# A change to a kernel

A Trainium2 kernel in raw Bass. Each change is traced through the code before it is run; then its result is given, and at the end why.

## The inputs

From the reference program:

~~~python
D_MODEL = 1024
BATCH = 1
SEQ = 256
DEPTH = 2
N_EVEN = (DEPTH + 1) // 2
N_ODD = DEPTH // 2
D_FF = 2816
N_MOD = 9
EPS = 1e-6
ATT_HEADS = 4
ATT_QK_DIM = 64
ATT_V_DIM = 2 * ATT_QK_DIM
QK_COLS = ATT_HEADS * 2 * ATT_QK_DIM
ATT_WIDTH = ATT_HEADS * ATT_V_DIM
Q_BLOCK = 128
POOL_WINDOWS = (2, 4, 8, 16)
POOL_GROUPS = len(POOL_WINDOWS)
POOL_WIDTH = D_MODEL // 2
POOL_GROUP_DIM = POOL_WIDTH // POOL_GROUPS
AB_IN_WIDTH = 2 * QK_COLS + ATT_WIDTH + POOL_WIDTH
MIX_WIDTH = ATT_WIDTH + POOL_WIDTH
CONV_WIDTH = D_MODEL
CONV_K = 3
DN_HEADS = 4
DN_HEAD_DIM = 128
DN_KEY_DIM = DN_HEADS * DN_HEAD_DIM
DN_VAL_DIM = DN_HEADS * DN_HEAD_DIM
DN_CONV = 4
DN_CHUNK = 64
CV_CHANNELS = 512
CV_KERNEL = 31
MLA_HEADS = 4
MLA_Q_LORA = 384
MLA_KV_LORA = 256
MLA_NOPE = 128
MLA_ROPE = 64
MLA_V = 128
ATTN_BLOCK = 128
ROPE_THETA = 10000.0
N_BRANCHES = 3
DEEPNORM_ALPHA = (2 * DEPTH) ** 0.25
DEEPNORM_BETA = (8 * DEPTH) ** -0.25
NORM_EPS = 1e-5
D_IN = sum(IN_SIZES)
def setup_inputs(seed=0):
    out = dict(first_inputs(seed))
    for name, value in second_inputs(seed + 1).items():
        if name != "x":
            out[name + "_2"] = value
    return out
def setup_inputs(seed=0):
    import zlib
    import numpy as np
    out = dict(_drawn_inputs(seed))
    spreads = {}
    factors = {'qk_norm_g': 3.956,
     'lambda_q1': 8.0,
     'lambda_q2': 2.885,
     'subln_g': 2.708,
     'b_gate_2': 8.0,
     'dn_a_log_2': 4.011,
     'dn_dt_bias_2': 3.927,
     'dn_norm_w_2': 8.0,
     'cv_glu_b_2': 8.0,
     'cv_dw_b_2': 8.0,
     'cv_ln_g_2': 8.0,
     'cv_ln_b_2': 8.0,
     'cv_b_pw2_2': 8.0,
     'mla_q_norm_w_2': 8.0,
     'mla_w_uq_2': 2.761,
     'mla_kv_norm_w_2': 8.0}
    for name, (base, spread) in spreads.items():
        noise = np.random.default_rng([zlib.crc32(name.encode()), seed]).standard_normal(out[name].shape)
        drawn = base * np.exp(spread * noise) if base else spread * noise
        out[name] = jnp.asarray(drawn.astype(out[name].dtype))
    for name, factor in factors.items():
        out[name] = (out[name] * factor).astype(out[name].dtype)
    return out
~~~

## The kernel

This version passes the check below. Parts that the changes do not touch are left out, as marked.

~~~python
import math
from contextlib import ExitStack
import concourse.bass as bass
from concourse import mybir
F32 = mybir.dt.float32
F32R = mybir.dt.float32r
BF16 = mybir.dt.bfloat16
I32 = mybir.dt.int32
ALU = mybir.AluOpType
ACT = mybir.ActivationFunctionType
AX = mybir.AxisListType.X
ds = bass.ds
P = 128
T = 256
TT = T // P
D = 1024
KT = D // P
# ... lines 18 to 22 left out
QK_DIM = 64
A_EPS = 1e-6
# ... lines 25 to 43 left out
def block_kernel(nc, a, out):
    keep = ExitStack()
    with keep:
        def sb(name, shape, dt=F32):
            return keep.enter_context(nc.sbuf_tensor(name, shape, dt))
        def sem(name):
            return keep.enter_context(nc.semaphore(name))
# ... lines 51 to 58 left out
        work = sb("work", [P, KT, T])
# ... lines 60 to 64 left out
        ones = sb("ones", [P, P])
        zeros = sb("zeros", [P, 512], BF16)
        diag = sb("diag", [P, 16, P])
        moment = sb("moment", [P, 32])
        rstd = sb("rstd", [P, 32])
        half_neg = sb("half_neg", [P, 32])
# ... lines 71 to 91 left out
        ab = sb("ab", [P, TT, 8])
        gl = sb("gl", [P, 12, 8])
        gcol = sb("gcol", [P, 8])
        def shaped(ap, shape):
            names = " ".join(f"d{i}" for i in range(len(shape)))
            sizes = {f"d{i}": n for i, n in enumerate(shape[:-1])}
            return ap if len(shape) == 1 else ap.rearrange(f"p ({names}) -> p {names}", **sizes)
        def flat(t):
            names = " ".join(f"d{i}" for i in range(len(t.shape) - 1))
            return t[:].rearrange(f"p {names} -> p ({names})") if len(t.shape) > 2 else t[:]
# ... lines 102 to 110 left out
        ada_raw = [flat(masked), flat(probs), flat(out_sb)] + [carve(D) for _ in range(3)]
        ada_acc = carve(6, D)
# ... lines 113 to 121 left out
        norm_col = carve(6, KT)
        gate_col = carve(6, KT)
        half_sel = carve(2)
        qk_gain = carve(2)
        lam_in = carve(4, parts=QK_DIM)
        lam_prod = carve(2, parts=QK_DIM)
        lam = carve(4)
        sub_gain = carve(1)
        carve = Carve()
        qk = carve(8, T)
        v_tok = carve(TT, 512)
        u_in = carve(4, T)
        win = [carve(4, T) for _ in range(2)]
# ... lines 135 to 141 stand in the diff
        qkv = carve(12, T)
        emat = carve(8, P)
        tmat = carve(8, P)
        amat = carve(8, P)
        qk_dec = carve(8, P)
        q_dec = carve(HEADS, P)
        low = carve(5, T)
        k_rope = carve(T, parts=64)
        gate = carve(KT, T)
        stage, sig, ptmp = silu_g, shaped(hid[:], (2, T)), shaped(silu_g[:], (2, T))
        z_act, glu = shaped(flat(masked), (4, T)), shaped(flat(probs), (4, T))
        conv = shaped(flat(diag)[:, 8 * P:16 * P], (4, T))
        carve = Carve(8 * P)
# ... lines 155 to 164 left out
        v_mla = carve(TT, 512)
        q_nope = work[:, 4:8, :]
        q_rope = shaped(flat(out_sb)[0:64, :], (HEADS, T))
        rot_q = shaped(flat(masked)[0:64, :], (HEADS, T))
        rot_k = weights[0:64, :]
        par = flat(out_sb)
# ... lines 171 to 173 left out
        y_rows = shaped(flat(mix_mem)[:, 12288 - 2048:12288], (TT, D))
        level_tmp = weights[:, 0:P]
        count_b = weights[0:64, P:P + 1].bitcast(I32)
        pos_i, angle, turns_f = flat(masked)[0:64, 0:T].bitcast(I32), probs[0:64, 0, 0, :], probs[0:64, 0, 1, :]
        rope_k = probs[0:64, 1, 0, :].bitcast(I32)
        ps = keep.enter_context(nc.psum_tensor("ps", [P, 8, 512], F32))
# ... lines 180 to 188 left out
        params2_in = sem("params2_in")
        lam_exp = sem("lam_exp")
        cv_scaled = sem("cv_scaled")
        x_in = sem("x_in")
        const_ready = sem("const_ready")
        const_dve = sem("const_dve")
        rows_turned = sem("rows_turned")
        cols_ready = sem("cols_ready")
        c_ready = sem("c_ready")
        x_turned = sem("x_turned")
        x_new = sem("x_new")
        squares = sem("squares")
# ... lines 201 to 206 stand in the diff
        gate_read = sem("gate_read")
        acc_ready = sem("acc_ready")
        hid_made = sem("hid_made")
        hid_hi_ready = sem("hid_hi_ready")
        hid_lo_ready = sem("hid_lo_ready")
        evac = sem("evac")
        y_made = sem("y_made")
        y_hi_ready = sem("y_hi_ready")
        y_lo_ready = sem("y_lo_ready")
        at_scores = sem("at_scores")
        at_masked = sem("at_masked")
        at_max = sem("at_max")
# ... lines 219 to 232 left out
        lam_done = sem("lam_done")
        lam_mm = sem("lam_mm")
# ... lines 235 to 307 left out
        def bc(ap, shape):
            return ap.broadcast_to(list(shape))
# ... lines 310 to 319 left out
        def call_n(l, j):
            return 6 + 3 * l + j
# ... lines 322 to 335 left out
        def _(sp):
# ... lines 337 to 372 left out
            def mix_a1():
                w = a["w_in_c"][0]
                for part in (1, 2, 0):
                    load(cols_of(w, part * D), KT)
                base = at.turns
                with sp.Fori(0, 3) as j:
                    at.turns = base + j
                    for part in (1, 2, 0):
                        load(cols_of(w, j * 256 + (part * D + 256)), KT)
# ... lines 382 to 389 left out
            for t in range(TT):
# ... lines 391 to 407 left out
            with sp.Fori(0, 2) as l:
# ... lines 409 to 419 left out
                for b, name in enumerate(("dn_w_o_2", "cv_w_pw2_2", "mla_w_o_2")):
                    for j in range(4):
                        load(cols_of(w_in, C_GATE + D * b + 256 * j), KT)
# ... lines 423 to 429 left out
            for t in range(TT):
                sp.dma_start(out[0, t * P:(t + 1) * P, :], x_out(t)).then_inc(stored, 16)
            sp.wait_ge(stored, 16 * TT)
        @block.gpsimd
        def _(pool):
# ... lines 435 to 438 left out
            def ada_unit(grp, k, j, slot):
                l, m = divmod(GROUPS[grp][0] + j, 9)
                w = a["w_ada"][l].rearrange("(k p) n -> p k n", p=P)
                src = w[:, k:k + 1, D * m:D * m + D] if isinstance(k, int) else w[:, ds(k, 1), D * m:D * m + D]
# ... lines 443 to 446 left out
            g.memset(half_neg[:], -0.5)
# ... lines 448 to 459 left out
                        pool.wait_ge(ada_used, u - ADA_SLOTS + 1)
                    ada_unit(0, k, j, u % ADA_SLOTS)
            for half in range(2):
                for j in range(2):
                    pool.dma_start(qk_gain[64 * half:64 * half + 64, j:j + 1],
                                   a["qk_norm_g"][0, j, :].rearrange("(p o) -> p o", o=1)).then_inc(params2_in, 16)
            for j, name in enumerate(("lambda_q1", "lambda_k1", "lambda_q2", "lambda_k2")):
                pool.dma_start(lam_in[:, j:j + 1], a[name].rearrange("o p -> p o")).then_inc(params2_in, 16)
            pool.dma_start(pool_w[:, :, :], a["pool_w"].rearrange("o g c d -> c (o g) d")).then_inc(params2_in, 16)
            def power(call, n, ready=moments, done=rstd_ready):
                pool.wait_ge(ready, call + 1)
                g.tensor_tensor(rstd[:, 0:n], moment[:, 0:n], half_neg[:, 0:n], ALU.pow).then_inc(done, 1)
# ... lines 472 to 479 stand in the diff
                    g.tensor_tensor(x_lo[:, k, :], whole[:, k, :], x_hi[:, k, :].bitcast(F32), ALU.subtract)\
                        .then_inc(x_lo_ready, 1)
            def ada_group(f):
                grp = group_of(f)
                if grp is None:
                    return
                width, unit0 = GROUPS[grp][1], GROUPS[grp][2]
                pool.wait_ge(ada_used, unit0)
                for j in range(width):
                    ada_unit(grp, 0, j, j)
                with pool.Fori(1, KT) as k:
                    for j in range(width):
                        pool.wait_ge(ada_used, k * width + (unit0 + j - width + 1))
                        ada_unit(grp, k, j, j)
            def windows():
                pool.wait_ge(evac, 8)
                for n, width in enumerate(WINDOWS):
# ... lines 497 to 499 left out
                    g.tensor_tensor(dst[:, n:4, half:T], src[:, n:4, half:T], src[:, n:4, 0:T - half], ALU.add)
# ... lines 501 to 504 left out
                last = g.tensor_tensor(inv_count[:], inv_count[:], u_in[:], ALU.subtract)
# ... lines 506 to 531 left out
            for s in range(LEVELS):
# ... lines 533 to 543 left out
                g.tensor_tensor(levels[:], levels[:], level_tmp, ALU.add)
# ... lines 545 to 555 left out
            g.tensor_tensor(inv_freq[:, 2:3], inv_freq[:, 0:1], inv_freq[:, 1:2], ALU.pow)
            pool.dma_start(pos_i, bc(a["positions_2"], (64, T))).then_inc(rope_in, 16)
# ... lines 558 to 564 left out
            with pool.Fori(0, 2) as l:
# ... lines 566 to 579 left out
                pool.dma_start(head_par[:, 0, :], bc(a["dn_a_log_2"][ds(l, 1), :], (P, 4))).then_inc(lay_small, 16)
                pool.dma_start(head_par[:, 1, :], bc(a["dn_dt_bias_2"][ds(l, 1), :], (P, 4))).then_inc(lay_small, 16)
                norm_power(call_n(l, 0))
# ... lines 583 to 585 left out
                for sh in range(TAPS):
# ... lines 587 to 589 left out
                    for t in (2, 3):
                        wcol = cols3[:, 4 * j + t:4 * j + t + 1]
                        if sh == 0:
                            g.tensor_tensor(conv[:, t, :], glu[:, t, :], bc(wcol, (P, T)), ALU.mult)
                            pool.drain()
                            g.tensor_scalar(conv[:, t, :], conv[:, t, :], cols1[:, CB_DW + t:CB_DW + t + 1], None, ALU.add)
# ... lines 596 to 598 left out
                    if sh:
                        for t in (2, 3):
                            g.tensor_tensor(conv[:, t, sh:T], conv[:, t, sh:T], ptmp[:, t - 2, 0:T - sh], ALU.add)
# ... lines 602 to 610 left out
                norm_power(call_n(l, 1))
                x_lo_parts(call_x(l, 1), x)
                norm_power(call_n(l, 2))
                x_lo_parts(call_x(l, 2), x)
        @block.tensor
        def _(pe):
# ... lines 617 to 623 left out
            def split_mm(dst, wh, wl, vh, vl, start, stop_):
                pe.matmul(dst, wh, vh, start=start, stop=False, skip_group_check=True)
                pe.matmul(dst, wh, vl, start=False, stop=False, skip_group_check=True)
                return pe.matmul(dst, wl, vh, start=False, stop=stop_, skip_group_check=True)
            def cols_chunk(bank, vh, vl, kt=KT, n=256, waits=None, order=None, first=0):
                s = take()
                h = w_hi[s][:, 0:kt * n].rearrange("p (k n) -> p k n", k=kt)
                lw = w_lo[s][:, 0:kt * n].rearrange("p (k n) -> p k n", k=kt)
                order = order or list(range(kt))
                for m in range(n // P):
                    dst = ps[:, bank + m // 2, T * (m % 2):T * (m % 2) + T]
                    for i, k in enumerate(order):
                        if m == 0 and waits is not None:
                            waits(i)
                        last = split_mm(dst, h[:, k, m * P:m * P + P], lw[:, k, m * P:m * P + P],
                                        vh[:, first + k, :], vl[:, first + k, :], i == 0, i == kt - 1)
                used(last)
            def x_waits(call):
                return lambda k: pe.wait_ge(x_lo_ready, call * 8 + (k + 1))
# ... lines 643 to 655 stand in the diff
            def down_chunk(call, i, last_pair=False, norm_n=None, with_mean=False):
                s = take()
                pe.wait_ge(hid_lo_ready, call * PAIRS + i + 1)
                h = w_hi[s][:].rearrange("p (k n) -> p k n", k=2)
                lw = w_lo[s][:].rearrange("p (k n) -> p k n", k=2)
                for m in range(KT):
                    for k in range(2):
                        last = split_mm(acc(m), h[:, k, m * P:m * P + P], lw[:, k, m * P:m * P + P],
                                        hid_hi[:, k, :], hid_lo[:, k, :], False, False)
                    if last_pair and m in (1, 3, 5):
                        last.then_inc(acc_ready, 1)
                    if norm_n is not None and m in (3, 5):
                        norm_stats(norm_n, with_mean, (m - 3, m - 2))
                used(last)
            def ffn(f, call, norm_n, with_mean=False, before_last=None):
# ... lines 671 to 686 left out
                down_chunk(f, PAIRS - 1, True, norm_n, with_mean)
            def mod_sums(grp):
                width, unit0 = GROUPS[grp][1], GROUPS[grp][2]
                pe.wait_ge(ada_used, unit0 + 8 * width)
                for j in range(width):
                    for t in range(KT):
                        last = pe.matmul(ps[:, 1, j * KT + t:j * KT + t + 1], ada_acc[:, j, t * P:t * P + P],
                                         ones[:, 0:1], start=True, stop=True)
                last.then_inc(mod_summed, 1)
            def head_sums(tiles, src, bank, ready, value):
                pe.wait_ge(ready, value)
                for i in range(tiles):
                    for t in range(TT):
                        c = i * TT + t
                        last = pe.matmul(ps[:, bank, c:c + 1], src[:, i, t * P:t * P + P], ones[:, 0:1],
                                         start=True, stop=True)
                last.then_inc(hd_stats, 1)
            def head_rows(call, n, bank):
                pe.wait_ge(hd_diag, call + 1)
                for i in range(0, n, 4):
                    w = min(4, n - i)
                    last = pe.matmul(ps[:, bank + i // 4, 0:w * P], ones[:], diag[:, i:i + w, :], start=True, stop=True)
# ... lines 709 to 733 left out
                    values(it)
            pe.wait_ge(const_ready, 1)
            pe.wait_ge(const_dve, 1)
            pe.wait_ge(params_in, 6 * 16)
            pe.transpose(ps[:, 0, 0:85], a_rows[:], ident[0:85, 0:85])
            pe.transpose(ps[:, 0, 128:200], b_rows[:, 0, :], ident[0:72, 0:72])
            pe.transpose(ps[:, 0, 256:328], b_rows[:, 1, :], ident[0:72, 0:72]).then_inc(rows_turned, 1)
            pe.wait_ge(x_in, 16 * TT)
            for m in range(KT):
                for t in range(TT):
                    last = pe.transpose(acc(m)[:, t * P:t * P + P], x_rows[:, t, m * P:m * P + P], ident[:])
                last.then_inc(x_turned, 1)
# ... lines 746 to 753 stand in the diff
                    if j >= 3:
                        pe.wait_ge(evac, j - 2)
                    if j in (4, 5):
                        s = take()
                        h = w_hi[s][:].rearrange("p (k n) -> p k n", k=KT)
                        lw = w_lo[s][:].rearrange("p (k n) -> p k n", k=KT)
                        for t in range(TT):
                            dst = ps[:, bank, T * t:T * t + T]
                            for k in range(KT):
                                xs = slice(t * P, t * P + P)
                                last = split_mm(dst, x_hi[:, k, xs], x_lo[:, k, xs], h[:, k, :], lw[:, k, :],
                                                k == 0, k == KT - 1)
# ... lines 766 to 768 left out
                    if j == 5:
                        pe.wait_ge(evac, 4)
                        for i in range(8):
                            for t in range(TT):
                                c = (i * TT + t) * 2
# ... lines 774 to 783 left out
                def score(h, b, bank):
                    for j in range(2):
                        part = slice(64 * j, 64 * j + 64)
# ... lines 787 to 803 left out
            def mix_a1():
# ... lines 805 to 812 left out
                        pe.wait_ge(y_made, j + 2)
                    cols_chunk(2, x_hi, x_lo)
                turn(0, True)
                base = at.turns
                with pe.Fori(1, 4) as j:
                    at.turns = base + j - 1
                    turn(j, False)
                    at.n -= 3
                at.turns = base
                at.n += 9
                for j in range(4):
                    cols_chunk(4 + j, y_hi, y_lo,
                               waits=(lambda i: pe.wait_ge(y_lo_ready, 4 + i // 2 + 1)) if j == 0 else None)
# ... lines 826 to 843 stand in the diff
            assert at.n == A_CHUNKS
            def mix_b(l):
                x_c = call_x(l, 0)
                evac0 = call_e(l, 0)
                def proj(g, n=256, waits=None):
                    if g >= 3:
                        pe.wait_ge(evac, evac0 + (g - 2))
                    cols_chunk(g % 3, x_hi, x_lo, n=n, waits=waits)
                pe.wait_ge(lay_small, l * 64 + 64)
                for g in range(3):
                    proj(g, waits=x_waits(x_c) if g == 0 else None)
                for t in range(TT):
                    for k in range(KT):
# ... lines 857 to 874 left out
                for i in range(8):
                    pe.matmul(ps[:, 4 + i // 4, (i % 4) * P:(i % 4) * P + P], diag[:, i, :], tri[:], start=True, stop=True)
                for i in range(8):
                    last = pe.matmul(ps[:, 6 + i // 4, (i % 4) * P:(i % 4) * P + P], diag[:, 8 + i, :], ident[:],
# ... lines 879 to 963 left out
                for i in range(4):
                    for t in range(TT):
                        pe.matmul(ps[:, 3, t:t + 1], work[:, 4 + i, t * P:t * P + P], ones[:, 0:1],
                                  start=(i == 0 and t == 0), stop=(i == 3), skip_group_check=True)
                        last = pe.matmul(ps[:, 3, 2 + t:3 + t], conv[:, i, t * P:t * P + P], ones[:, 0:1],
                                         start=False, stop=(i == 3), skip_group_check=True)
# ... lines 970 to 974 left out
                for i in range(5):
                    for t in range(TT):
                        c = t if i < 3 else 2 + t
                        last = pe.matmul(ps[:, 3, c:c + 1], work[:, i, t * P:t * P + P], ones[:, 0:1],
                                         start=(i == 0 and t == 0), stop=(i in (2, 4)), skip_group_check=True)
# ... lines 980 to 1002 left out
                for t in range(TT):
# ... lines 1004 to 1020 left out
                for j in range(4):
                    cols_chunk(4 + j, y_hi, y_lo,
                               waits=(lambda i: pe.wait_ge(y_lo_ready, call_y(l, 6) + i // 2 + 1)) if j == 0 else None)
                    if j:
                        norm_stats(call_n(l, 1), True, (2 * j - 2, 2 * j - 1))
            with pe.Fori(0, 2) as l:
                at.turns = l * LAYER_TURNS
                at.n = B0
                def turn_params():
                    pe.wait_ge(lay_rows, l * (17 * 16) + 17 * 16)
                    pe.transpose(ps[:, 2, 0:106], rows1[:], ident[0:106, 0:106])
                    pe.transpose(ps[:, 2, 128:176], rows2[:], ident[0:48, 0:48])
                    pe.transpose(ps[:, 2, 256:380], rows3[:], ident[0:124, 0:124]).then_inc(lay_turned, 1)
# ... lines 1034 to 1045 stand in the diff
                    last = pe.transpose(ps[:, 4 + 2 * t + m // 4, (m % 4) * P:(m % 4) * P + P],
                                        x[:, m, t * P:t * P + P], ident[:])
                    if m % 4 == 3:
                        last.then_inc(out_turned, 1)
        @block.scalar
        def _(act):
            f = nc.scalar.activation
            at = Place()
            limit = [A_CHUNKS]
            def convert():
                s, n = at.slot(), chunk_cols(at.n)
                act.wait_ge(landed[s], 16 * (at.turn() + 1))
                if at.n >= RING:
# ... lines 1059 to 1072 left out
            def norm_out(n, shift, dst, gain=lambda k: 1.0):
                for k in range(KT):
                    act.wait_ge(scaled, n * 8 + (k + 1))
# ... lines 1076 to 1112 left out
            def exps(it, item0, heads, scale):
# ... lines 1114 to 1117 left out
                for j in range(heads):
                    last = f(probs[:, it % 2, j, 0:n], masked[:, it % 2, j, 0:n], ACT.Exp,
# ... lines 1120 to 1172 left out
                    ahead(n + 6)
                    y_round(4, 2 + j + 1, work, j)
                    if j == 2:
                        act.wait_ge(rope_conv, 1)
                        f(sin_t[:], angle, ACT.Sin)
                        f(cos_t[:], angle, ACT.Sin, scale=0.5).then_inc(rope_sin, 1)
            sq(0, 0)
            act.wait_ge(mod_ready, 1)
            ahead(3)
            norm_out(0, shift_of(0), work)
            ffn(0, 0)
            sq(1, 1)
# ... lines 1185 to 1191 stand in the diff
            ahead(A_FFN[1] + 3)
            norm_out(2, shift_of(2), work)
            ffn(A_FFN[1], 1)
            sq(3, 3)
            act.wait_ge(mod_ready, 3)
            norm_out(3, shift_of(3), work)
            ffn(A_FFN[2], 2)
            sq(4, 4)
            act.wait_ge(mod_ready, 4)
            norm_out(4, shift_of(4), work)
            ahead(A_MIX[1] + 3)
            mix_a1(A_MIX[1])
# ... lines 1204 to 1210 left out
            def mix_b(l):
# ... lines 1212 to 1235 left out
                for g in range(6):
# ... lines 1237 to 1245 left out
                    if g == 3:
                        act.wait_ge(ab_mm, l + 1)
                        f(ab[:], ps[:, 3, 0:16].rearrange("p (t n) -> p t n", t=TT), ACT.Copy).then_inc(ab_copied, 1)
                        act.wait_ge(kr_mm, l + 1)
                        f(k_rope[:], ps[0:64, 4, 0:T], ACT.Copy).then_inc(ab_copied, 1)
                    if g == 4:
                        act.wait_ge(ab_in, l + 1)
                        f(gl[:, 2, :], gl[:, 1, :], ACT.Exp)
                        f(gl[:, 3, :].rearrange("p (t h) -> p t h", t=TT), ab[:, :, 4:8], ACT.Exp, scale=-1.0)
                        f(gl[:, 4, 0:4], head_par[:, 0, :], ACT.Exp).then_inc(ab_exp, 1)
# ... lines 1256 to 1272 left out
                f(emat[:], emat[:], ACT.Exp)
                f(gl[:, 8, 0:4], gcol[:, 4:8], ACT.Exp)
                f(gl[:, 8, 4:8], gl[:, 11, 0:4], ACT.Exp)
                f(q_dec[:], ps[:, 5, :].rearrange("p (h n) -> p h n", h=HEADS), ACT.Exp)
# ... lines 1277 to 1333 left out
            with act.Fori(0, 2) as l:
# ... lines 1335 to 1339 left out
                sq(call_n(l, 0), call_x(l, 0))
                act.wait_ge(lay_cols, l + 1)
                norm_out(call_n(l, 0), col(LN_B[0]), x, col(LN_G[0]))
                ahead(B_MIX + 3)
                mix_b(l)
                sq(call_n(l, 1), call_x(l, 1), B_MIX + 35)
                ahead(B_FFN[1] + 3)
                norm_out(call_n(l, 1), col(LN_B[1]), x, col(LN_G[1]))
                ffn(B_FFN[1], l * 2 + 5)
                sq(call_n(l, 2), call_x(l, 2))
                norm_out(call_n(l, 2), col(LN_B[2]), x, col(LN_G[2]))
# ... lines 1351 to 1354 left out
        def _(dve):
# ... lines 1356 to 1358 left out
            def convert():
                s, n = at.slot(), chunk_cols(at.n)
                dve.wait_ge(hi_ready, at.count() + 1)
                v.tensor_tensor(w_lo[s][:, 0:n], raw[s][:, 0:n], w_hi[s][:, 0:n].bitcast(F32), ALU.subtract)\
# ... lines 1363 to 1369 left out
            def lo_of(dst, whole, hi):
                return v.tensor_tensor(dst, whole, hi.bitcast(F32), ALU.subtract)
            def make_diag(n, done):
                v.tensor_tensor(diag[:, 0:n, :], bc(ident[:].unsqueeze(1), (P, n, P)),
                                bc(rstd[:, 0:n].unsqueeze(2), (P, n, P)), ALU.mult).then_inc(done, 1)
            def mean_moments(bank, n, eps, done):
                v.tensor_scalar(small[:, 0:4], ps[:, bank, 0:4], 1.0 / n, None, ALU.mult)
                dve.drain()
                v.tensor_tensor(small[:, 4:6], small[:, 2:4], small[:, 2:4], ALU.mult)
                dve.drain()
                v.tensor_tensor(small[:, 6:8], small[:, 0:2], small[:, 4:6], ALU.subtract)
                dve.drain()
                v.tensor_scalar(moment[:, 0:2], small[:, 6:8], 0.0, eps, ALU.max, ALU.add).then_inc(done, 1)
            def mean_scales():
                v.scalar_tensor_tensor(out=rstd[:, 2:4], in0=small[:, 2:4], scalar=-1.0, in1=rstd[:, 0:2],
                                       op0=ALU.mult, op1=ALU.mult)
# ... lines 1386 to 1418 stand in the diff
                    v.scalar_tensor_tensor(out=x[:, m, :], in0=acc(m), scalar=gate_col[:, n, m:m + 1], in1=x[:, m, :],
                                           op0=ALU.mult, op1=ALU.add).then_inc(x_new, 1)
            def residual_b(scale, call, last):
                for m in range(KT):
                    acc_done(call, m, last)
                    v.scalar_tensor_tensor(out=x[:, m, :], in0=x[:, m, :], scalar=scale, in1=acc(m),
                                           op0=ALU.mult, op1=ALU.add).then_inc(x_new, 1)
            def residual_chunks(b, how):
                for c in range(4):
                    ahead(b + c + 3)
                    chunk_done(b + c)
                    for m in (2 * c, 2 * c + 1):
                        how(m)
                ahead(b + 7)
            def ada_steps(grp, k, js):
# ... lines 1434 to 1436 left out
                for j in js:
# ... lines 1438 to 1446 left out
                    else:
                        v.scalar_tensor_tensor(out=ada_acc[:, j, :], in0=ada_raw[slot], scalar=ck,
                                               in1=ada_acc[:, j, :], op0=ALU.mult, op1=ALU.add).then_inc(ada_used, 1)
            def mod_finish(grp):
                m0, width = GROUPS[grp][0], GROUPS[grp][1]
                dve.wait_ge(mod_summed, grp + 1)
                v.tensor_tensor(mod[:, m0:m0 + width, :], ps[:, 1, 0:width * KT].rearrange("p (j t) -> p j t", t=KT),
                                b_cols.rearrange("p l (j t) -> p (l j) t", t=KT)[:, m0:m0 + width, :], ALU.add)
                dve.drain()
                for m in range(m0, m0 + width):
                    n = m // 3
                    if m % 3 == 1:
                        v.scalar_tensor_tensor(out=norm_col[:, n, :], in0=mod[:, m, :], scalar=1.0,
                                               in1=a_cols[:, 8 * n:8 * n + 8], op0=ALU.add, op1=ALU.mult)
# ... lines 1461 to 1521 left out
            def attention(item0, heads, scale):
                def mask(it):
# ... lines 1524 to 1529 left out
                    v.tensor_tensor(masked[:, par, 0:heads, 0:n], src,
                                    bc(cmask[:, T - n:T].unsqueeze(1), (P, heads, n)), ALU.add)\
# ... lines 1532 to 1537 left out
                def weight(it):
# ... lines 1539 to 1549 left out
                    v.tensor_scalar(weights[:, 0:n], probs[:, par, 1, 0:n], recips[:, it, 1:2], lam[:, 0:1],
                                    ALU.mult, ALU.mult)
                    dve.drain()
                    v.scalar_tensor_tensor(out=weights[:, 0:n], in0=probs[:, par, 0, 0:n], scalar=recips[:, it, 0:1],
                                           in1=weights[:, 0:n], op0=ALU.mult, op1=ALU.add).then_inc(at_weights, 1)
# ... lines 1555 to 1559 left out
            def y_rest(count, whole, pair):
                dve.wait_ge(y_hi_ready, count)
                sl = slice(2 * pair, 2 * pair + 2)
                lo_of(y_lo[:, sl, :], whole[:, sl, :], y_hi[:, sl, :]).then_inc(y_lo_ready, 1)
            def head_scales(call, bank, n, inv, eps):
                dve.wait_ge(hd_stats, call + 1)
                v.tensor_scalar(moment[:, 0:n], ps[:, bank, 0:n], inv, eps, ALU.mult, ALU.add).then_inc(hd_moment, 1)
                dve.wait_ge(hd_rstd, call + 1)
            v.memset(ones[:], 1.0)
# ... lines 1569 to 1581 left out
            for n, width in enumerate(WINDOWS):
# ... lines 1583 to 1592 left out
            v.tensor_tensor(lam_prod[:, 0:1], lam_in[:, 0:1], lam_in[:, 1:2], ALU.mult)
            v.tensor_tensor(lam_prod[:, 1:2], lam_in[:, 2:3], lam_in[:, 3:4], ALU.mult)
# ... lines 1595 to 1600 left out
            def mix_a0(b):
                for j in range(8):
                    ahead(b + j + 3)
                    if j == 5:
                        head_scales(0, 4, 32, 1.0 / QK_DIM, A_EPS)
                        v.tensor_copy(bc_half[:].rearrange("p i (s n) -> p (i s) n", s=2),
                                      bc(rstd[:].unsqueeze(2), (P, 32, 64))).then_inc(hd_diag, 1)
                dve.wait_ge(lam_exp, 1)
                v.tensor_tensor(lam[:, 3:4], lam[:, 2:3], lam[:, 1:2], ALU.subtract)
                dve.drain()
                v.tensor_scalar(lam[:, 0:1], lam[:, 3:4], -LAM_INIT, None, ALU.add)
# ... lines 1612 to 1619 left out
                head_scales(1, 4, 8, 1.0 / P, A_EPS)
                make_diag(8, hd_diag)
# ... lines 1622 to 1631 left out
            def rope_angles():
# ... lines 1633 to 1644 left out
                for part in (part1, part2, two_pi - part1 - part2):
                    dve.drain()
                    v.scalar_tensor_tensor(out=angle, in0=turns_f, scalar=-part, in1=angle, op0=ALU.mult, op1=ALU.add)
                dve.drain()
                v.tensor_scalar(angle, angle, 3.1415925, -3.1415925, ALU.min, ALU.max).then_inc(rope_conv, 1)
            def rope_cosines():
# ... lines 1651 to 1653 left out
                v.tensor_scalar(cos_t[:], cos_t[:], -2.0, 1.0, ALU.mult, ALU.add)
            def gated(n):
                return lambda m: v.scalar_tensor_tensor(
                    out=x[:, m, :], in0=acc(m), scalar=gate_col[:, n, m:m + 1], in1=x[:, m, :],
                    op0=ALU.mult, op1=ALU.add).then_inc(x_new, 1)
            def mix_a1(b):
                for j in range(4):
# ... lines 1661 to 1667 left out
                    for tap in range(3):
                        for i in range(2):
# ... lines 1670 to 1673 left out
                            else:
                                v.scalar_tensor_tensor(out=work[:, t, :], in0=vpad[:, i, tap:T + tap], scalar=col,
                                                       in1=work[:, t, :], op0=ALU.mult, op1=ALU.add)
# ... lines 1677 to 1703 left out
            def mix_b(l):
# ... lines 1705 to 1707 left out
                def log_decay():
                    dve.wait_ge(ab_exp, l + 1)
                    v.tensor_scalar(gl[:, 5, :], gl[:, 2, :], 2.0, None, ALU.add)
                    v.tensor_scalar(gl[:, 10, :], gl[:, 3, :], 1.0, None, ALU.add)
# ... lines 1712 to 1720 left out
                    for odd in (13, 11, 9, 7, 5, 3):
                        dve.drain()
                        v.scalar_tensor_tensor(out=gl[:, 5, :], in0=gl[:, 5, :], scalar=1.0 / odd, in1=gl[:, 7, :],
                                               op0=ALU.add, op1=ALU.mult)
                    dve.drain()
                    v.scalar_tensor_tensor(out=gl[:, 5, :], in0=gl[:, 5, :], scalar=1.0, in1=gl[:, 6, :],
                                           op0=ALU.add, op1=ALU.mult)
                    v.tensor_scalar(gl[:, 0, :], gl[:, 0, :], 0.0, None, ALU.max)
                    dve.drain()
                    v.scalar_tensor_tensor(out=gl[:, 5, :], in0=gl[:, 5, :], scalar=2.0, in1=gl[:, 0, :],
                                           op0=ALU.mult, op1=ALU.add)
                    dve.drain()
                    v.scalar_tensor_tensor(out=gl[:, 9, :].rearrange("p (t h) -> p t h", t=TT),
                                           in0=gl[:, 5, :].rearrange("p (t h) -> p t h", t=TT), scalar=-1.0,
                                           in1=bc(gl[:, 4, 0:4].unsqueeze(1), (P, TT, 4)), op0=ALU.mult, op1=ALU.mult)
                tap_at = [0]
                def taps(n):
                    for sh in range(tap_at[0], tap_at[0] + n):
                        j = TAPS - 1 - sh
                        for t in (0, 1):
                            wcol = cols3[:, 4 * j + t:4 * j + t + 1]
                            if sh == 0:
                                v.tensor_scalar(conv[:, t, :], glu[:, t, :], wcol, cols1[:, CB_DW + t:CB_DW + t + 1],
                                                ALU.mult, ALU.add)
                            else:
                                v.scalar_tensor_tensor(out=conv[:, t, sh:T], in0=glu[:, t, 0:T - sh], scalar=wcol,
                                                       in1=conv[:, t, sh:T], op0=ALU.mult, op1=ALU.add)
                        dve.drain()
                    tap_at[0] += n
                def level(s):
                    v.scalar_tensor_tensor(out=bmat, in0=bc(levels[:].unsqueeze(1), (P, 8, P)), scalar=s + 1.0,
                                           in1=amat, op0=ALU.is_equal, op1=ALU.mult).then_inc(b_ready, 1)
                for g in range(6):
                    ahead(n0 + g + 3)
                    evacuated(g)
                    for tap in (2, 1, 0):
                        sh = 3 - tap
                        for i in range(2):
                            t = 2 * g + i
                            last = v.scalar_tensor_tensor(
                                out=qkv[:, t, sh:T], in0=stage[:, T * i:T * i + T - sh],
                                scalar=cols2[:, 12 * tap + t:12 * tap + t + 1], in1=qkv[:, t, sh:T],
                                op0=ALU.mult, op1=ALU.add)
# ... lines 1764 to 1766 left out
                    if g == 3:
                        dve.wait_ge(ab_copied, l * 2 + 2)
                        v.tensor_tensor(gl[:, 0, :].rearrange("p (t h) -> p t h", t=TT), ab[:, :, 0:4],
                                        bc(head_par[:, 1, :].unsqueeze(1), (P, TT, 4)), ALU.add)
# ... lines 1771 to 1780 left out
                make_diag(16, hd_diag)
# ... lines 1782 to 1787 left out
                v.tensor_copy(diag[:, 0:8, :], bc(gl[:, 9, :].unsqueeze(2), (P, 8, P)))
                v.tensor_copy(diag[:, 8:16, :], bc(gl[:, 10, :].unsqueeze(2), (P, 8, P))).then_inc(g_ready, 1)
# ... lines 1790 to 1796 left out
                for c in range(2):
                    v.tensor_tensor(emat[:, 4 * c:4 * c + 4, :], ps[:, 4 + c, :].rearrange("p (h n) -> p h n", n=P),
                                    bc(gcol[:, 4 * c:4 * c + 4].unsqueeze(2), (P, 4, P)), ALU.subtract)
                v.tensor_tensor(gl[:, 11, 0:4], ps[:, 4, :].rearrange("p (h n) -> p h n", n=P)[:, :, P - 1],
                                gcol[:, 0:4], ALU.subtract)
# ... lines 1802 to 1807 left out
                v.tensor_tensor(emat[:], emat[:], bc(tri[:].unsqueeze(1), (P, 8, P)), ALU.mult)
# ... lines 1809 to 1813 left out
                for c in range(2):
                    cs = slice(4 * c, 4 * c + 4)
# ... lines 1816 to 1819 left out
                v.tensor_copy(dmat[:], bc(ident[:].unsqueeze(1), (P, 8, P)))
                v.tensor_copy(emat[:], bc(ident[:].unsqueeze(1), (P, 8, P))).then_inc(inv_ready, 1)
# ... lines 1822 to 1825 left out
                for c in range(2):
                    col = gl[:, 8, 4:8] if c == 0 else gl[:, 7, 0:4]
                    v.tensor_tensor(k_tok[:, c, :].rearrange("p (h n) -> p h n", n=P),
                                    ps[:, 4 + c, :].rearrange("p (h n) -> p h n", n=P),
                                    bc(col.unsqueeze(2), (P, 4, P)), ALU.mult)
                    last = v.tensor_tensor(v_beta[:, c, :].rearrange("p (h n) -> p h n", n=P),
                                           ps[:, 6 + c, :].rearrange("p (h n) -> p h n", n=P),
                                           bc(gl[:, 10, 4 * c:4 * c + 4].unsqueeze(2), (P, 4, P)), ALU.mult)
                last.then_inc(tok_done, 1)
                ahead(n0 + 19)
                for s in range(LEVELS):
# ... lines 1837 to 1841 left out
                    v.tensor_tensor(dmat[:], dmat[:], ps[:, 6:8, :].rearrange("p b (h n) -> p (b h) n", n=P), ALU.subtract)
                    dve.wait_ge(inv_mm, l * (2 * LEVELS) + (2 * s + 2))
                    v.tensor_tensor(emat[:], emat[:], ps[:, 4:6, :].rearrange("p b (h n) -> p (b h) n", n=P), ALU.subtract)\
# ... lines 1845 to 1852 left out
                v.tensor_tensor(u_sb[:, 4:8, :], u_sb[:, 4:8, :], ps[:, 4, :].rearrange("p (h n) -> p h n", n=P), ALU.subtract)\
# ... lines 1854 to 1856 left out
                make_diag(8, hd_diag)
# ... lines 1858 to 1860 left out
                for i in range(2):
                    sl = slice(2 * i, 2 * i + 2)
                    v.scalar_tensor_tensor(out=work[:, sl, :], in0=out_sb[:, sl, :], scalar=cols1[:, CB_DN:CB_DN + 1],
# ... lines 1864 to 1866 left out
                    v.tensor_tensor(work[:, sl, :], work[:, sl, :], z_act[:, sl, :], ALU.mult).then_inc(y_made, 1)
# ... lines 1868 to 1882 left out
                mean_moments(3, 512, B_EPS, hd_moment)
                dve.wait_ge(hd_rstd, call_h(l, 2) + 1)
                mean_scales()
                make_diag(4, hd_diag)
                dve.wait_ge(hd_rows, call_h(l, 2) + 1)
                for i in range(2):
                    pair = conv[:, 2 * i:2 * i + 2, :]
                    v.tensor_tensor(pair, pair, bc(ps[:, 3, 0:T].unsqueeze(1), (P, 2, T)), ALU.mult)
                    dve.drain()
                    v.tensor_tensor(pair, pair, bc(ps[:, 3, T:2 * T].unsqueeze(1), (P, 2, T)), ALU.add)\
# ... lines 1893 to 1897 left out
                for m in range(KT):
                    v.scalar_tensor_tensor(out=gate[:, m, :], in0=acc(m), scalar=cols1[:, CB_PW2 + m:CB_PW2 + m + 1],
                                           in1=gate[:, m, :], op0=ALU.add, op1=ALU.mult)
                dve.drain()
                v.tensor_tensor(merged[:], merged[:], gate[:], ALU.add).then_inc(branch_free, 1)
                ahead(n0 + 32)
                dve.wait_ge(hd_stats, call_h(l, 3) + 1)
                v.tensor_scalar(moment[:, 0:2], ps[:, 3, 0:2], 1.0 / 384, B_EPS, ALU.mult, ALU.add)
                v.tensor_scalar(moment[:, 2:4], ps[:, 3, 2:4], 1.0 / 256, B_EPS, ALU.mult, ALU.add).then_inc(hd_moment, 1)
                dve.wait_ge(hd_rstd, call_h(l, 3) + 1)
                make_diag(4, hd_diag)
# ... lines 1909 to 1917 left out
                v.tensor_tensor(rot_q[:], ps[0:64, 4:6, :].rearrange("p b (k n) -> p (b k) n", k=2),
                                bc(sin_t[:].unsqueeze(1), (64, HEADS, T)), ALU.mult)
                v.tensor_tensor(rot_k, ps[0:64, 3, 0:T], sin_t[:], ALU.mult)
                v.tensor_tensor(q_rope[:], q_rope[:], bc(cos_t[:].unsqueeze(1), (64, HEADS, T)), ALU.mult)
                v.tensor_tensor(k_rope[:], k_rope[:], cos_t[:], ALU.mult)
                dve.drain()
                v.tensor_tensor(q_rope[:], q_rope[:], rot_q[:], ALU.add)
                v.tensor_tensor(k_rope[:], k_rope[:], rot_k, ALU.add).then_inc(rope_done, 1)
# ... lines 1926 to 1931 left out
                for i in range(5):
                    if i < 4:
                        sl = slice(2 * i, 2 * i + 2)
                        v.tensor_tensor(gate[:, sl, :], gate[:, sl, :], ps[:, 4 + i, :].rearrange("p (k n) -> p k n", k=2),
                                        ALU.mult)
                        dve.drain()
                        v.tensor_tensor(merged[:, sl, :], merged[:, sl, :], gate[:, sl, :], ALU.add).then_inc(y_made, 1)
                    if i:
                        y_rest(call_y(l, 6 + i), merged, i - 1)
                residual_chunks(n0 + 35, lambda m: v.scalar_tensor_tensor(
                    out=x[:, m, :], in0=x[:, m, :], scalar=ALPHA, in1=acc(m), op0=ALU.mult, op1=ALU.add)
                    .then_inc(x_new, 1))
            with dve.Fori(0, 2) as l:
# ... lines 1945 to 1955 left out
                norm_b(call_n(l, 0), 4 * B_EPS)
                ahead(B_MIX + 3)
                mix_b(l)
                norm_b(call_n(l, 1), B_EPS)
                ffn(B_FFN[1], l * 2 + 5)
                residual_b(2 * ALPHA, l * 2 + 5, B_FFN[1] + FFN_CH - 1)
                norm_b(call_n(l, 2), 4 * B_EPS)
# ... lines 1963 to 1978 left out
~~~

## The check

Each version is built for the chip and then run in the instruction-level simulator with its race detector on. The run must end, and the outputs must be finite and agree with the reference within bounds. A version can fail by a data race, a semaphore race, a deadlock, NaN or inf, wrong values, a read of memory that it has not written, or a refusal by the build. The simulator fills memory that was never written with NaN and refuses most reads of bytes that still belong to an earlier tile.

## Change 1, to the kernel above

~~~diff
--- before.py
+++ after.py
@@ -135,7 +135,6 @@
         count_i = carve(T).bitcast(I32)
         c_sb = carve(2, T)
         x_rows = shaped(flat(diag), (TT, D))
-        var_row, mean_row, square_row, rstd_row = (flat(diag)[:, T * i:T * i + T] for i in range(4))
         bc_half = diag
         carve = Carve()
         bmat = carve(8, P)
@@ -201,6 +200,8 @@
         stats = sem("stats")
         moments = sem("moments")
         rstd_ready = sem("rstd_ready")
+        diag_ready = sem("diag_ready")
+        rows_ready = sem("rows_ready")
         scaled = sem("scaled")
         x_hi_ready = sem("x_hi_ready")
         x_lo_ready = sem("x_lo_ready")
@@ -472,8 +473,7 @@
             def head_power(call, n):
                 power(call, n, hd_moment, hd_rstd)
             def norm_power(n):
-                pool.wait_ge(moments, n + 1)
-                g.tensor_tensor(rstd_row, var_row, bc(half_neg[:, 0:1], (P, T)), ALU.pow).then_inc(rstd_ready, 1)
+                power(n, 2)
             def x_lo_parts(call, whole):
                 for k in range(KT):
                     pool.wait_ge(x_hi_ready, call * 8 + (k + 1))
@@ -643,13 +643,18 @@
             def norm_stats(n, with_mean, tiles):
                 for m in tiles:
                     pe.wait_ge(squares, n * 8 + (m + 1))
-                    if with_mean:
-                        pe.matmul(ps[:, 3, 0:T], ones[:], x[:, m, :], start=(m == 0), stop=(m == KT - 1),
-                                  skip_group_check=True)
-                    last = pe.matmul(ps[:, 2, 0:T], ones[:], work[:, m, :], start=(m == 0), stop=(m == KT - 1),
-                                     skip_group_check=True)
+                    for t in range(TT):
+                        last = pe.matmul(ps[:, 2, t:t + 1], work[:, m, t * P:t * P + P], ones[:, 0:1],
+                                         start=(m == 0 and t == 0), stop=(m == KT - 1), skip_group_check=True)
+                        if with_mean:
+                            last = pe.matmul(ps[:, 2, 2 + t:3 + t], x[:, m, t * P:t * P + P], ones[:, 0:1],
+                                             start=False, stop=(m == KT - 1), skip_group_check=True)
                     if m == KT - 1:
                         last.then_inc(stats, 1)
+            def norm_rows(n, with_mean):
+                pe.wait_ge(diag_ready, n + 1)
+                w = (2 if with_mean else 1) * TT
+                pe.matmul(ps[:, 3, 0:w * P], ones[:], diag[:, 0:w, :], start=True, stop=True).then_inc(rows_ready, 1)
             def clear_sums():
                 for b in range(4, 8):
                     pe.matmul(ps[:, b, :], zeros[:, 0:P], zeros[:], start=True, stop=True, skip_group_check=True)
@@ -746,8 +751,10 @@
             mod_sums(0)
             norm_stats(0, False, range(KT))
             clear_sums()
+            norm_rows(0, False)
             ffn(0, 0, 1, False, lambda: mod_sums(1))
             norm_stats(1, False, range(4, KT))
+            norm_rows(1, False)
             def mix_a0():
                 for j in range(8):
                     bank = j % 3
@@ -826,18 +833,22 @@
                     if j:
                         norm_stats(5, False, (2 * j - 2, 2 * j - 1))
             pe.wait_ge(lam_done, 1)
-            pe.matmul(ps[:, 3, 400:402], ones[0:64, :], lam_prod[:], start=True, stop=True).then_inc(lam_mm, 1)
+            pe.matmul(ps[:, 2, 400:402], ones[0:64, :], lam_prod[:], start=True, stop=True).then_inc(lam_mm, 1)
             mix_a0()
             norm_stats(2, False, (6, 7))
             clear_sums()
+            norm_rows(2, False)
             ffn(1, 2, 3, False, lambda: mod_sums(2))
             norm_stats(3, False, range(4, KT))
             clear_sums()
+            norm_rows(3, False)
             ffn(2, 3, 4, False, lambda: mod_sums(3))
             norm_stats(4, False, range(4, KT))
+            norm_rows(4, False)
             mix_a1()
             norm_stats(5, False, (6, 7))
             clear_sums()
+            norm_rows(5, False)
             ffn(3, 5, None)
             pe.wait_ge(x_new, 6 * 8 + 8)
             clear_sums()
@@ -1034,12 +1045,15 @@
                 turn_params()
                 ffn(l * 2 + 4, l * 3 + 6, call_n(l, 0), True, lambda: pe.wait_ge(lay_cols, l + 1))
                 norm_stats(call_n(l, 0), True, range(4, KT))
+                norm_rows(call_n(l, 0), True)
                 mix_b(l)
                 norm_stats(call_n(l, 1), True, (6, 7))
                 clear_sums()
+                norm_rows(call_n(l, 1), True)
                 ffn(l * 2 + 5, call_x(l, 1), call_n(l, 2), True)
                 norm_stats(call_n(l, 2), True, range(4, KT))
                 clear_sums()
+                norm_rows(call_n(l, 2), True)
             pe.wait_ge(x_lo_ready, 13 * 8)
             for t in range(TT):
                 for m in range(KT):
@@ -1185,7 +1199,7 @@
             act.wait_ge(mod_ready, 2)
             norm_out(1, shift_of(1), work)
             act.wait_ge(lam_mm, 1)
-            f(lam[:, 1:3], ps[:, 3, 400:402], ACT.Exp).then_inc(lam_exp, 1)
+            f(lam[:, 1:3], ps[:, 2, 400:402], ACT.Exp).then_inc(lam_exp, 1)
             ahead(A_MIX[0] + 3)
             mix_a0(A_MIX[0])
             sq(2, 2, A_MIX[0] + 8)
@@ -1386,33 +1400,26 @@
                 dve.drain()
             def norm_a(n):
                 dve.wait_ge(stats, n + 1)
-                v.tensor_scalar(var_row, ps[:, 2, 0:T], 1.0 / D, A_EPS, ALU.mult, ALU.add).then_inc(moments, 1)
+                v.tensor_scalar(moment[:, 0:2], ps[:, 2, 0:2], 1.0 / D, A_EPS, ALU.mult, ALU.add).then_inc(moments, 1)
                 dve.wait_ge(rstd_ready, n + 1)
+                make_diag(2, diag_ready)
+                dve.wait_ge(rows_ready, n + 1)
                 for k in range(KT):
                     v.scalar_tensor_tensor(out=work[:, k, :], in0=x[:, k, :], scalar=norm_col[:, n, k:k + 1],
-                                           in1=rstd_row, op0=ALU.mult, op1=ALU.mult).then_inc(scaled, 1)
+                                           in1=ps[:, 3, 0:T], op0=ALU.mult, op1=ALU.mult).then_inc(scaled, 1)
             def norm_b(n, eps):
                 dve.wait_ge(stats, n + 1)
-                v.tensor_scalar(mean_row, ps[:, 3, 0:T], -1.0 / D, None, ALU.mult)
-                dve.drain()
-                v.tensor_tensor(square_row, mean_row, mean_row, ALU.mult)
-                dve.drain()
-                v.scalar_tensor_tensor(out=var_row, in0=ps[:, 2, 0:T], scalar=1.0 / D, in1=square_row,
-                                       op0=ALU.mult, op1=ALU.subtract)
-                dve.drain()
-                v.tensor_scalar(var_row, var_row, 0.0, eps, ALU.max, ALU.add).then_inc(moments, 1)
-                pairs = [slice(2 * i, 2 * i + 2) for i in range(4)]
-                for sl in pairs[:2]:
-                    v.tensor_tensor(work[:, sl, :], x[:, sl, :], bc(mean_row.unsqueeze(1), (P, 2, T)), ALU.add)
-                dve.drain()
+                mean_moments(2, D, eps, moments)
                 dve.wait_ge(rstd_ready, n + 1)
-                for i, sl in enumerate(pairs):
-                    v.tensor_tensor(work[:, sl, :], work[:, sl, :], bc(rstd_row.unsqueeze(1), (P, 2, T)), ALU.mult)\
-                        .then_inc(scaled, 2)
-                    if i < 2:
-                        v.tensor_tensor(work[:, pairs[i + 2], :], x[:, pairs[i + 2], :],
-                                        bc(mean_row.unsqueeze(1), (P, 2, T)), ALU.add)
+                mean_scales()
+                make_diag(4, diag_ready)
+                dve.wait_ge(rows_ready, n + 1)
+                for i in range(4):
+                    sl = slice(2 * i, 2 * i + 2)
+                    v.tensor_tensor(work[:, sl, :], x[:, sl, :], bc(ps[:, 3, 0:T].unsqueeze(1), (P, 2, T)), ALU.mult)
                     dve.drain()
+                    v.tensor_tensor(work[:, sl, :], work[:, sl, :], bc(ps[:, 3, T:2 * T].unsqueeze(1), (P, 2, T)),
+                                    ALU.add).then_inc(scaled, 2)
             def residual_a(n, call, last):
                 for m in range(KT):
                     acc_done(call, m, last)
~~~

### Trace

1. The hunks in order:
- The row views over `diag` go (four rows of T, so `diag[:, 0:8, :]`).
- Semaphores `diag_ready` and `rows_ready` are added.
- Pool `norm_power` becomes `power(n, 2)`, on `moment`, `half_neg`, `rstd`.
- PE `norm_stats` makes column sums in bank 2, columns 0:2 and 2:4; new `norm_rows` writes bank 3 from `diag`.
- Twelve norms get a `norm_rows` call; calls 0 to 5 are printed singly, 6 to 11 in the loop.
- The lambda matmul and its ACT read move from bank 3 to bank 2, columns 400:402.
- DVE `norm_a` and `norm_b` use `moment`, `make_diag` and bank 3.

2. Are the sums right? For m=0, t=0 the squares matmul has `start=True` at bank 2 column 0. The Trainium skill's PSUM page says this clears the whole bank's bits on the written quadrants. With a mean, column 2 follows with `start=False` on a clear bit and overwrites; t=1 does the same for columns 1 and 3. At m=4 and m=7 all add. No later tile sends another `start`. The output is [128 tokens, 1]: `work[:, m, t*P:...]` as stationary is K=128 by M=128, and `ones[:, 0:1]` is N=1. Between split calls the printed matmuls go to accumulator banks 4 to 7. The sums hold.

3. Does the `stats` increment cover everything? At m=7 `last` is t=1's final matmul, the mean one when there is a mean. Matmuls complete in program order, so count n+1 stands for all of them.

4. Arithmetic in `norm_b`: `mean_moments(2, D, eps, moments)` scales columns 0:4 by 1/1024, squares `small[:, 2:4]`, subtracts, clamps and adds eps, with drains between. Pool raises `moment[:, 0:2]` to -0.5 into `rstd[:, 0:2]`. `mean_scales` writes -mean*rstd to `rstd[:, 2:4]`; the drain that heads the last hunk's context closes it. `make_diag(4, ...)` then `ones.T @ diag` puts rstd in bank 3 columns 0:256 and -mean*rstd in 256:512. x*rstd plus that is the layer norm. For `norm_a`, w=2, N=256, x*norm_col*rstd. Four blocks of 128 fill exactly one bank.

5. Are all bytes written before use? `small[:, 0:8]` is filled inside `mean_moments`. `half_neg` is memset in full on Pool, before the ADA loop. `ones` is covered by `const_dve`. `diag[:, 0:2]` or `0:4` is written under `diag_ready` before PE reads it. Nothing is unwritten.

6. Can `moment`, `rstd` or `diag` be overwritten early? DVE writes `moment`, Pool waits `moments` n+1, then DVE waits `rstd_ready` n+1. Pool's next write of `rstd` waits for a later DVE moment, behind `make_diag` in DVE's queue. DVE waits `rows_ready` n+1 before its next use of `diag`, so PE's read is over. The first user, `x_rows`, was already overwritten in slots 0:8 by the removed rows; the new footprint is a subset. `conv` sits at slots 8:16, untouched.

7. Is `work` overwritten while PE still reads squares? DVE's first write to `work` now follows `stats`, `rstd_ready` and `rows_ready`. The removed early mean additions also followed `stats`, so no lost wait matters here.

8. Who else touches bank 3 while DVE reads the rows? The reads last until `scaled` 8(n+1). The next PE phase starts with a chunk whose `x_waits` go to k=7; `x_lo_ready` depends on `x_hi_ready`, from ACT after `scaled`. In `mix_b`, `proj(0)` goes to bank 0 and waits for all eight; the bank 3 ab matmuls follow. In `mix_a0` the first chunk is bank 0. The first bank of `ffn` is in lines left out; only that first chunk could meet the reads, and any later one is behind all eight waits. Before `norm_rows` itself, PE waits `diag_ready`, so earlier DVE reads of bank 3 are past.

9. Is the lambda move safe? PE: `norm_rows(1)` waits `diag_ready` 2, which follows DVE's `moments` read of bank 2. So writing 400:402 of bank 2 collides with nothing on DVE, which now reads bank 3. The stats are already consumed, so `start=True` there costs nothing. Leaving it in bank 3 would have met DVE's row reads; the move avoids that.

10. The other side: ACT reads bank 2 after `lam_mm`. PE goes on into `mix_a0`: j=0 bank 0, j=1 bank 1, j=2 bank 2 over columns 0:512, and `if j >= 3` gives j=2 no `evac` wait. Is the ACT read ordered before j=2? The `x_lo` waits only show `norm_out(1)`, which stands before the lambda read. But j=2 takes chunk A_MIX[0]+2, and ACT converts it under `ahead(A_MIX[0] + 3)`, printed directly after the read. DVE's low half waits `hi_ready` from that conversion, and PE waits for the low half. ACT is strict FIFO by the skill's tensor page, so the read is done. This holds if ACT's `ffn` stops its lookahead at chunk A_MIX[0]+1; the same +3 pattern in `residual_chunks` fits that (last `ahead(b + 6)`, then `ahead(b + 7)`). The body of ACT's `ffn` is left out.

11. Can the added PE wait deadlock? For n=1: PE finishes `norm_stats(1)`, DVE's `norm_a(1)` needs `stats` 2 and Pool's power, neither of which needs a later PE instruction. The lambda matmul after `norm_rows` feeds `lam_exp`, waited by DVE only at the end of the `mix_a0` chunk loop. In the loop, `turn_params` comes before the call-6 statistics and the next iteration's one after `norm_rows(call_n(0,2))`, matching `norm_b` at the end of DVE's body. For n=2, `clear_sums` needs nothing new. No cycle appears.

12. Counts: calls are 0..5, then 6+3l+j up to 11. Each gives one increment of `diag_ready` and `rows_ready`, against n+1 waits. One producer each, so no ambiguous wait.

13. Legality: `norm_a` and `norm_b` take one PSUM input and one SBUF tensor; Pool touches only SBUF; PE operands are SBUF float32 and outputs stay in one bank.

14. No fault is found. The riskiest new access is ACT's read of `ps[:, 2, 400:402]` against PE's j=2 chunk, closed by `ahead(A_MIX[0] + 3)` placed after it. The forecast is a pass, with a bank race there as the main residual risk.

Verdict before the run: it passes the check (chance of passing: 84 in 100).

### Result

The version passed the check.

## Why change 1 passed

A near version failed with a data race:

~~~text
PsumBankConflict: PSUM bank conflict (core 0): DVE READ(ps) and the earlier PE WRITE(ps) both use PSUM bank 3, partitions 0-31, and nothing orders them: the earlier instruction is PE instruction #1706 and engine DVE is only synchronized with PE instructions through #1705.
Prior Instruction I-2135 :  PE Matmult wait:S[lam_done]>=1 out=[dt.float32@ps_set+1936:[[4096, 128], [1, 2]]] in=[dt.float32@mix_mem_set+12137:[[12288, 64], [1, 2]], dt.float32@ones_set:[[128, 64], [1, 128]]] start_tensor_calc=True stop_tensor_calc=True tile_size=(64, 128) tile_position=(0, 0)  update:S[lam_mm]++1
[cut]
~~~

From that version to this one:

~~~diff
--- before.py
+++ after.py
@@ -834,5 +834,5 @@
                         norm_stats(5, False, (2 * j - 2, 2 * j - 1))
             pe.wait_ge(lam_done, 1)
-            pe.matmul(ps[:, 3, 400:402], ones[0:64, :], lam_prod[:], start=True, stop=True).then_inc(lam_mm, 1)
+            pe.matmul(ps[:, 2, 400:402], ones[0:64, :], lam_prod[:], start=True, stop=True).then_inc(lam_mm, 1)
             mix_a0()
             norm_stats(2, False, (6, 7))
@@ -1200,5 +1200,5 @@
             norm_out(1, shift_of(1), work)
             act.wait_ge(lam_mm, 1)
-            f(lam[:, 1:3], ps[:, 3, 400:402], ACT.Exp).then_inc(lam_exp, 1)
+            f(lam[:, 1:3], ps[:, 2, 400:402], ACT.Exp).then_inc(lam_exp, 1)
             ahead(A_MIX[0] + 3)
             mix_a0(A_MIX[0])
~~~

The easiest place to break is the lambda matmul, which PE issues right after `norm_rows(1, False)`. The change makes `norm_a` read `ps[:, 3, 0:T]` as `in1` for eight tiles. After `rows_ready`, nothing makes PE wait for those reads before this matmul: its own wait is `lam_done`.

The near version still wrote `ps[:, 3, 400:402]`. Its message names that write: `wait:S[lam_done]>=1`, `update:S[lam_mm]++1`, and offset 1936, which is 3 × 512 + 400. DVE is synchronized only through PE #1705, likely `norm_rows(1)`; the lambda matmul is #1706. The DVE reader, not identified in full, is likely `norm_a(1)`. Different columns do not help: the message's rule, and the Trainium skill's PSUM page, go by bank and partitions.

Moving it to `ps[:, 2, 400:402]` is safe. DVE's read of bank 2 in `norm_a` precedes `moments`, then `rstd_ready`, then `make_diag(2, diag_ready)`, and PE waits for `diag_ready` inside `norm_rows`. In the earlier passing kernel bank 3 was safe because `norm_a` read its scale from `rstd_row` in SBUF.

The ACT read moved too. It stands before `ahead(A_MIX[0] + 3)`, ahead of PE's j=2 chunk in bank 2.

The trace in hindsight. The forecast was right. Step 9 decided it: it saw that leaving the lambda matmul in bank 3 "would have met DVE's row reads", which is the near version's message. Step 8 is false for three calls: "The next PE phase starts with a chunk whose `x_waits` go to k=7". After `norm_rows(1, False)` the next PE matmul is the lambda one, behind `lam_done` only; step 9 covers it. After `norm_rows(call_n(l, 2), True)` no chunk comes first either: for l=0 the next iteration's `turn_params` transposes follow, behind `lay_rows` only, and for l=1 the output transposes, behind `x_lo_ready`. These two do no harm, since they write bank 2 and banks 4 to 7, not bank 3.

Step 10 rested on the unprinted bodies of ACT's `ffn`, `ahead` and `take`, and step 8 on PE's `ffn`. The pass settles those doubts for the simulator; the chip was not run.

To carry over. When a change makes an engine read a PSUM bank at a new time, list every other write to that bank issued after the read's producer, and every other engine's read of that bank, even in other columns, and find the wait that orders each one against the new read. When a write moves to another bank, trace that bank's readers and next writer as well.
